# A change to a kernel

A Trainium2 kernel in Tile. Each change is traced through the code before it is run; then its result is given, and at the end why.

## The inputs

From the reference program:

~~~python
D_MODEL = 1024
BATCH = 1
SEQ = 128
DEPTH = 2
DEC_BATCH = 1
DEC_SEQ = 1024
PAST_LEN = 128
GRID_W = 64
ROPE_BASE = 10000.0
EPS = 1e-6
BLK = 128
WINDOW = 128
NEG_INF = -1e30
N_AB = (DEPTH + 1) // 2
N_C = DEPTH // 2
A_HEADS = 8
A_KV_HEADS = 2
A_GROUP = A_HEADS // A_KV_HEADS
A_HEAD_DIM = 64
A_WIDTH = A_HEADS * A_HEAD_DIM
A_KV_WIDTH = A_KV_HEADS * A_HEAD_DIM
A_SCALE = A_HEAD_DIM ** -0.5
SSD_HEADS = 16
SSD_HEAD_DIM = 64
SSD_INNER = SSD_HEADS * SSD_HEAD_DIM
SSD_GROUPS = 2
SSD_STATE = 64
CONV_K = 5
CONV_CH = SSD_INNER + 2 * SSD_GROUPS * SSD_STATE
CHUNK = 128
AB_IN = 2 * A_WIDTH + 2 * A_KV_WIDTH + SSD_INNER + CONV_CH + 2 * SSD_HEADS
AB_OUT_IN = A_WIDTH + SSD_INNER
MLA_HEADS = 16
MLA_NOPE = 64
MLA_ROPE = 32
MLA_V = 64
Q_LORA = 256
KV_LORA = 128
MLA_WIDTH = MLA_HEADS * MLA_V
MLA_IN = Q_LORA + KV_LORA + MLA_ROPE + MLA_WIDTH
MLA_SCALE = (MLA_NOPE + MLA_ROPE) ** -0.5
kernel_name = "hybrid_swa_ssd_mla_prefix_dit_step"
~~~

The reference program's inputs, by name, type and shape:

~~~text
x_prompt: float32 [1, 128, 1024]
x_sample: float32 [1, 1024, 1024]
cache_a_k: float32 [1, 1, 128, 2, 64]
cache_a_v: float32 [1, 1, 128, 2, 64]
state_ssd_fwd: float32 [1, 1, 16, 64, 64]
state_ssd_bwd: float32 [1, 1, 16, 64, 64]
cache_mla_ckv: float32 [1, 1, 128, 128]
cache_mla_kpe: float32 [1, 1, 128, 32]
c: float32 [1, 1024]
c_ctx: float32 [1024]
ada_w: float32 [2, 1024, 3072]
ada_b: float32 [2, 3072]
norm_w: float32 [2, 1024]
ab_w_in: float32 [1, 1024, 3616]
ab_sink: float32 [1, 8]
ab_conv_w: float32 [1, 5, 1280]
ab_conv_b: float32 [1, 1280]
ab_dt_bias: float32 [1, 2, 16]
ab_a_log: float32 [1, 2, 16]
ab_d_skip: float32 [1, 16]
ab_gnorm_w: float32 [1, 1024]
ab_w_out: float32 [1, 1536, 1024]
mla_w_in: float32 [1, 1024, 1440]
mla_q_norm_w: float32 [1, 256]
mla_kv_norm_w: float32 [1, 128]
mla_w_uq: float32 [1, 256, 1536]
mla_w_ukv: float32 [1, 128, 2048]
mla_w_out: float32 [1, 1024, 1024]
final_norm_w: float32 [1024]
~~~

## The kernel

This version passes the check below. Parts that the changes do not touch are left out, as marked.

~~~python
import math
from contextlib import ExitStack
from functools import partial
from itertools import chain, cycle
import numpy as np
import concourse.bass as bass
import concourse.tile as tile
from concourse import mybir
from concourse._compat import with_exitstack
F32 = mybir.dt.float32
F32R = mybir.dt.float32r
AF = mybir.ActivationFunctionType
# ... lines 13 to 15 left out
DRAM = bass.MemoryType.DRAM
D = 1024
NL = 1024
NP = 128
T = NL + NP
NT = T // 128
# ... lines 22 to 28 stand in the diff
GRID_W = 64
ROPE_BASE = 10000.0
SCALE_A = 64 ** -0.5
SCALE_M = 96 ** -0.5
def rope_tables(dim):
    row = np.repeat(np.arange(NL // GRID_W), GRID_W).astype(np.float32)
    col = np.tile(np.arange(GRID_W), NL // GRID_W).astype(np.float32)
    nf = dim // 4
    inv = (np.float32(1.0) / (np.float32(ROPE_BASE) ** (np.arange(nf, dtype=np.float32) / np.float32(nf)))).astype(np.float32)
# ... lines 38 to 40 left out
    sign = np.concatenate([-np.ones(nf), np.ones(nf)] * 2).astype(np.float32)
    cos = np.ones((T, dim), np.float32)
    sin = np.zeros((T, dim), np.float32)
# ... lines 44 to 46 left out
def shape_constants():
    i = np.arange(128)
    ident = np.eye(128, dtype=np.float32)
    upper = (i[:, None] <= i[None, :]).astype(np.float32)
    lower = (i[:, None] >= i[None, :]).astype(np.float32)
    after = (i[:, None] > i[None, :]).astype(np.float32)
    before = (i[:, None] < i[None, :]).astype(np.float32)
    tri = np.stack([upper, lower, after, before, np.ones((128, 128), np.float32)], axis=1)
    c0, s0 = rope_tables(64)
# ... lines 56 to 70 left out
class Segment:
    def __init__(self, name, cols):
        self.name, self.cols, self.free = name, cols, [(0, cols)]
        self.tile = self.dtype = None
    def take(self, n, right):
        n = (n + 7) // 8 * 8
        spans = [f for f in self.free if f[1] - f[0] >= n]
        if not spans:
            return None
        f = spans[-1] if right else spans[0]
        at = f[1] - n if right else f[0]
        self.free.remove(f)
        self.free += [x for x in ((f[0], at), (at + n, f[1])) if x[0] < x[1]]
        self.free.sort()
        return self, at, at + n
    def give(self, a, b):
        out = []
        for a, b in sorted(self.free + [(a, b)]):
            if out and out[-1][1] == a:
                out[-1] = (out[-1][0], b)
            else:
# ... lines 92 to 101 stand in the diff
        s = self.segs[name]
        assert s.free == [(0, s.cols)], (name, s.free)
        if s.dtype != dtype:
# ... lines 105 to 111 stand in the diff
                if got:
                    return got
        assert False, (n, dtype, at, {k: v.free for k, v in self.segs.items()})
class Space:
    def __init__(self, mem, right=False):
        self.mem, self.right, self.rings = mem, right, {}
    def tile(self, shape, dtype, tag=None, name=None, bufs=1, at=None):
        n = int(np.prod(shape[1:]))
        key = tag or name
        if key not in self.rings:
            self.rings[key] = [[self.mem.take(n, dtype, at, self.right) for _ in range(bufs)], 0]
        spans, turn = self.rings[key]
        self.rings[key][1] += 1
        s, a, b = spans[turn % len(spans)]
        assert n <= b - a, key
        v = s.tile[0:shape[0], a:a + n]
        if dtype != s.dtype:
            v = v.bitcast(dtype)
        if len(shape) > 2:
            d = "abcde"[:len(shape) - 1]
            v = v.rearrange(f"p ({' '.join(d)}) -> p {' '.join(d)}", **dict(zip(d[1:], shape[2:])))
        return v
    def reserve(self, key, n, bufs, at=None, dtype=F32):
        assert key not in self.rings, key
        self.rings[key] = [[self.mem.take(n, dtype, at, self.right) for _ in range(bufs)], 0]
    def widen(self, *keys):
# ... lines 138 to 144 stand in the diff
            assert turn % len(spans) == turn % (len(spans) - 1) == 0
            s, a, b = spans.pop()
            s.give(a, b)
    def drop(self, *keys):
        for k in keys:
            for s, a, b in self.rings.pop(k)[0]:
                s.give(a, b)
    def close(self):
        self.drop(*list(self.rings))
    def __enter__(self):
        return self
    def __exit__(self, *a):
        self.close()
class Steps:
    def __init__(self):
        self.now, self.due, self.last = 0, {}, {}
    def after(self, n, f, *a):
        self.due.setdefault(self.now + n, []).append(partial(f, *a))
    def behind(self, n, f, *a):
        self.last.setdefault(self.now + n, []).append(partial(f, *a))
    def tick(self):
        self.now += 1
        for due in (self.due, self.last):
            for f in due.pop(self.now, ()):
# ... lines 169 to 172 left out
def bcast_rows(ap, n):
    return ap.unsqueeze(0).broadcast_to([n] + list(ap.shape))
@with_exitstack
def hybrid_trunk(ctx: ExitStack, tc: tile.TileContext, I, O, dbg=None, stage=99):
    nc = tc.nc
    pe, act, dve, pool, dma = nc.tensor, nc.scalar, nc.vector, nc.gpsimd, nc.sync
# ... lines 179 to 185 stand in the diff
        return t
    def scratch(name, shape):
        return dr.tile(shape, F32, tag=name, name=name)
    def psum(tag, name):
        return ps.tile([128, 512], F32, tag=tag, name=name, bufs=2)
    def split(hi, lo, src, scale=None, lo_eng=None):
        lo_eng = lo_eng or dve
        if scale is None:
            act.copy(hi, src)
# ... lines 195 to 198 left out
    def mm3(out, ah, al, bh, bl, first, last):
        pe.matmul(out, ah, bh, start=first, stop=False)
        pe.matmul(out, ah, bl, start=False, stop=False)
        pe.matmul(out, al, bh, start=False, stop=last)
    ident = const("ident", [128, 128], I["k_ident"])
    sels = {n: const(f"sel{n}", [n + 1, 2], I["k_sel"][4 - n:5]) for n in (2, 4)}
    vecs = cp.tile([128, 96], F32, tag="vecs", name="vecs")
    shift = cp.tile([128, 2, KT, 2], F32, tag="shift", name="shift")
    scl = cp.tile([128, 2, KT, 2], F32, tag="scl", name="scl")
    cond32 = cp.tile([128, KT, 2], F32, tag="cond32", name="cond32")
    condT = cp.tile([128, KT, 4], F32R, tag="condT", name="condT")
    dts = cp.tile([128, NT, 32], F32, tag="dts", name="dts")
    normw = vecs[:, 0:16].rearrange("p (l k) -> p l k", l=2)
    gate_d = scratch("gate_d", [2, 2, D])
    qs_d = scratch("qs_d", [NT, 2, 128, 512])
    qm_d = scratch("qm_d", [NT, 2, 65, 512])
    es_d = scratch("es_d", [NT, 8, 128])
    den_d = scratch("den_d", [NT, 8, 128])
    rd_d = scratch("rd_d", [NT, 8, 128])
# ... lines 218 to 224 stand in the diff
    cum_d = scratch("cum_d", [W16, 2, 128])
    H_d = scratch("H_d", [NLT, 128, D])
    x1_d = scratch("x1_d", [T, D])
    h1_d = scratch("h1_d", [KT, 128, T])
    g1_d = scratch("g1_d", [KT, 128, T])
    o1_d = scratch("o1_d", [KT, 128, T])
# ... lines 231 to 237 stand in the diff
        raw = raw.rearrange("p (k n) -> p k n", k=shape[1])
        dma.dma_start(raw, src)
        return raw
    def slab(src, c0, n=256, scale=None, rows=(0, KT), sp=None, bufs=2, lo_eng=None):
        k0, k1 = rows
        sp = sp or wp
        wh = sp.tile([128, k1 - k0, n], F32R, tag="wh", name="wh", bufs=bufs)
        wl = sp.tile([128, k1 - k0, n], F32R, tag="wl", name="wl", bufs=bufs)
        v = src.rearrange("(k p) n -> p k n", p=128)
        kc = 512 // n
        for k in range(0, k1 - k0, kc):
            raw = raw_block([128, kc, n], v[:, k0 + k:k0 + k + kc, c0:c0 + n])
            split(wh[:, k:k + kc], wl[:, k:k + kc], raw, scale, lo_eng)
        return wh, wl
    def condition():
        with Space(mem) as p:
# ... lines 254 to 256 left out
            th = p.tile([16, 128], F32, name="th")
            act.activation(th, cin, AF.Tanh, scale=0.5)
# ... lines 259 to 261 left out
            full = cond32
            dve.tensor_scalar(full, pt[:, 0:16].rearrange("p (j k) -> p k j", j=2), 0.5, None, ALU.mult)
            split(condT[:, :, 0:2], condT[:, :, 2:4], full)
# ... lines 265 to 272 left out
            pt = psum("tr", "pt")
            pe.transpose(pt[:, 0:96], vrow, ident[0:96, 0:96])
            dve.tensor_copy(vecs, pt[:, 0:96])
            dve.tensor_scalar(vecs[:, 16:76], vecs[:, 16:76], 0.5, None, ALU.mult)
    def modulation(sp, l, j, parts):
        c0 = j * 256
        n = 4 if parts else 2
        rows = cp.tile([5, 256], F32, tag="rows", name="rows", bufs=2)[0:n + 1]
        dma.dma_start(rows[n:n + 1], I["ada_b"][l:l + 1, c0:c0 + 256])
# ... lines 282 to 291 stand in the diff
                    raw = raw_block([128, 2, 256], v[:, k:k + 2, c0:c0 + 256], sp)
                pe.matmul(acc[0:2, 0:256], cond32[:, k], raw[:, k % 2], start=(k == 0), stop=(k == KT - 1))
        act.copy(rows[0:n], acc[0:n, 0:256])
        sel = sels[n]
        cg, ks = j // 4, slice((j % 4) * 2, (j % 4) * 2 + 2)
        if cg < 2:
            pt = psum("tr", "pt")
            for k in range(2):
                pe.matmul(pt[:, 2 * k:2 * k + 2], rows[:, k * 128:(k + 1) * 128], sel, start=True, stop=True)
# ... lines 301 to 303 left out
            else:
                dve.scalar_tensor_tensor(scl[:, l, ks], pv, 1.0, normw[:, l, ks].unsqueeze(2).broadcast_to([128, 2, 2]), ALU.add, ALU.mult)
        else:
            pt = psum("tr", "pt")
            pe.matmul(pt[0:2, 0:256], sel, rows, start=True, stop=True)
            gs = cp.tile([2, 256], F32, tag="gs", name="gs", bufs=1)
            act.copy(gs, pt[0:2, 0:256])
            dma.dma_start(gate_d[l, :, c0 - 2 * D:c0 - 2 * D + 256], gs)
    later = [(0, 8 + j) for j in range(4)] + [(1, j) for j in range(12)]
    def some_modulation(sp, n=1):
        for _ in range(n):
            if later:
                modulation(sp, *later.pop(0), True)
    def rstd_of(p, ssq, n, width):
        r = p.tile([128, width], F32, tag="rstd", name="rstd", bufs=4)
        pool.tensor_scalar(r, ssq, 1.0 / n, EPS, ALU.mult, ALU.add)
        half = p.tile([128, width], F32, tag="rhalf", name="rhalf", bufs=4)
# ... lines 321 to 328 left out
    def weave(main, n_main, aux, n_aux):
        done = 0
        for i, _ in enumerate(main):
            while done < n_aux and done * n_main < n_aux * (i + 1):
                next(aux, None)
                done += 1
        for _ in aux:
            pass
# ... lines 337 to 339 left out
    def transposed(sp, name):
        return [[sp.tile([128, KT, CH], F32R, name=f"{name}{i}{c}") for i in range(2)] for c in range(NCH)]
    condition()
    hp = Space(mem, right=True)
    hT = transposed(hp, "h")
    with Space(mem) as p:
        xh = p.tile([128, NT, D], F32, name="xh", at="G")
        for t in range(NT):
# ... lines 348 to 351 left out
            ssq = p.tile([128, 1], F32, tag="ssq", name="ssq", bufs=4)
# ... lines 353 to 370 left out
    w0 = I["ab_w_in"][0]
    NB = NT + 1
    CACHE = NT
# ... lines 374 to 381 left out
        acc = psum("mm", "acc")
# ... lines 383 to 386 left out
    with Space(mem) as p:
# ... lines 388 to 395 left out
        def rope_tok(p, out, src, t, heads, bufs=2):
# ... lines 397 to 425 left out
        with Space(mem) as wk:
# ... lines 427 to 431 left out
            wh = wk.tile([128, KT, 288], F32R, name="wkvh")
            wl = wk.tile([128, KT, 288], F32R, name="wkvl")
# ... lines 434 to 457 left out
        def query_tile(qp, kv, t, w):
# ... lines 459 to 477 left out
            else:
# ... lines 479 to 481 left out
                for j in range(4):
# ... lines 483 to 485 left out
                    junk = qp.tile([128, 512], F32, tag="junk", name="junk", bufs=2)
# ... lines 487 to 500 left out
            act.copy(erow, pt[0:4, 128:256])
            dma.dma_start(qm_d[t, kv, 64].rearrange("(h n) -> h n", h=4), mrow.bitcast(F32))
            dma.dma_start(es_d[t, kv * 4:kv * 4 + 4], erow)
        def zproj(zp, w):
            for q in range(4):
                for t in range(NT):
                    acc = tok_proj(t, w, 256)
                    th = zp.tile([128, 256], F32, tag="zth", name="zth", bufs=3)
                    act.activation(th, acc, AF.Tanh)
                    dve.scalar_tensor_tensor(th, th, 1.0, acc, ALU.add, ALU.mult)
                    dma.dma_start(z_d[t * 128:(t + 1) * 128, q * 256:(q + 1) * 256], th)
                    if t == 6 and q < 3:
                        wn = zw(q + 1)
                    yield
                w = wn
        with Space(mem) as qp:
            wp.widen("wh", "wl")
            weave(queries(qp, wq), 18, zproj(qp, wz), 36)
        wp.narrow("wh", "wl")
    if stage <= 2:
# ... lines 521 to 531 stand in the diff
        tri = p.tile([128, 5, 128], F32, name="tri")
        dma.dma_start(tri, I["k_tri"])
        alog = p.tile([128, 32], F32, name="alog")
        dma.dma_start(alog, bcast_rows(I["ab_a_log"].rearrange("o a h -> (o a h)"), 128))
        act.activation(alog, alog, AF.Exp)
# ... lines 537 to 544 left out
        dve.tensor_scalar(sv, e, 2.0, None, ALU.add)
# ... lines 546 to 549 left out
        for n in (13, 11, 9, 7, 5, 3):
            dve.scalar_tensor_tensor(po, po, 1.0 / n, s2, ALU.add, ALU.mult)
# ... lines 552 to 588 left out
    def fm_proj(w, b, hT, c):
        acc = psum("mm", "acc")
        ws = slice(b * 128, (b + 1) * 128)
        for k in range(KT):
            mm3(acc[:, 0:CH], w[0][:, k, ws], w[1][:, k, ws], hT[c][0][:, k], hT[c][1][:, k], k == 0, k == KT - 1)
        return acc[:, 0:CH]
    def silu_of(sp, acc):
        th = sp.tile([128, CH], F32, tag="gth", name="gth", bufs=2)
# ... lines 597 to 599 left out
    def attention0(p):
# ... lines 601 to 604 left out
        for t in range(NT):
            tok = slice(t * 128, (t + 1) * 128)
            for kv in range(2):
# ... lines 608 to 611 left out
                if t == NLT:
                    blocks = [(t, None)]
                else:
                    blocks = [(t, None), (CACHE, None)]
# ... lines 616 to 620 left out
                for n, (kb, msk) in enumerate(blocks):
# ... lines 622 to 627 left out
                    ph = p.tile([128, 512], F32R, tag="ph", name="ph", bufs=2)
                    pl = p.tile([128, 512], F32R, tag="pl", name="pl", bufs=1)
                    act.activation(pf, sc, AF.Exp, scale=SCALE_A)
                    act.activation(ph, sc, AF.Exp, scale=SCALE_A)
                    (pool if n % 2 else dve).tensor_tensor(pl, pf, ph.bitcast(F32), ALU.subtract)
                    vh = VH[:, kb, kv]
                    pe.matmul(acc[0:65], vh, ph, start=(n == 0), stop=False)
                    pe.matmul(acc[0:64], VL[:, kb, kv], ph, start=False, stop=False)
                    pe.matmul(acc[0:65], vh, pl, start=False, stop=(n == len(blocks) - 1))
                o = p.tile([65, 512], F32, tag="o", name="o", bufs=2)
                act.copy(o, acc[0:65])
                dma.dma_start(den_d[t, kv * 4:kv * 4 + 4].rearrange("(o h) n -> o (h n)", o=1), o[64:65])
                ov = o[0:64].rearrange("p (pr par n) -> p par pr n", pr=2, par=2)
                for par in range(2):
                    dma.dma_start(o_d[kv * 2:kv * 2 + 2, par * 64:(par + 1) * 64, tok].rearrange("k p n -> p k n"), ov[:, par])
                yield
            dn = p.tile([64, 16], F32, tag="dn", name="dn", bufs=2)
            en = p.tile([64, 16], F32, tag="en", name="en", bufs=2)
            flat = lambda a: a[t].rearrange("s n -> (s n)").rearrange("(p c) -> p c", c=16)
            dma.dma_start(dn, flat(den_d))
            dma.dma_start(en, flat(es_d))
            dve.tensor_tensor(dn, dn, en, ALU.add)
# ... lines 650 to 655 stand in the diff
        pool.memset(ub[:, 0:2], 0.0)
        pool.memset(ub[:, NL + 2:NL + 4], 0.0)
        pool.memset(ub[:, T + 4:T + 6], 0.0)
        def evac(c, acc):
            if c < 2:
                act.copy(ub[:, 2 + c * CH:2 + (c + 1) * CH], acc)
            else:
# ... lines 663 to 679 stand in the diff
                    dve.scalar_tensor_tensor(u, ub[:, j:j + W], tap(j), u, ALU.mult, ALU.add)
                act.activation(th, u, AF.Tanh)
                dve.scalar_tensor_tensor(th, th, 1.0, u, ALU.add, ALU.mult)
                at = lambda t: (t * 128 if t < NLT else NL + 2)
                if fb >= 8:
# ... lines 685 to 708 stand in the diff
            if next(cv, StopIteration) is StopIteration and all(done):
                break
        p.close()
        for tag in ("ot", "rb", "gth"):
# ... lines 713 to 721 stand in the diff
    wo_todo = [(k, q) for q in range(2) for k in range(12)]
    def out_weights(n):
        for k, q in wo_todo[:n]:
            wh = op5.tile([128, 512], F32R, name=f"woh{k}{q}")
            wl = op5.tile([128, 512], F32R, name=f"wol{k}{q}")
            raw = raw_block([128, 1, 512], wo[k * 128:(k + 1) * 128, q * 512:(q + 1) * 512].unsqueeze(1))
# ... lines 728 to 733 stand in the diff
            cols = slice(c * CH, (c + 1) * CH)
            for b in range(4):
                ot = p.tile([128, CH], F32, tag="ot", name="ot", bufs=2)
                rb = p.tile([128, 3, 128], F32, tag="rb", name="rb", bufs=1)
                dma.dma_start(ot, o_d[b, :, cols])
                for par in range(2):
                    dma.dma_start(rb[par * 64:(par + 1) * 64], bcast_rows(rd_d[c * 3:c * 3 + 3, b * 2 + par], 64))
                pool.tensor_tensor(ot, ot, rb.rearrange("p t n -> p (t n)"), ALU.mult)
                th = silu_of(p, fm_proj(ws[b // 2], b % 2, hT, c))
                dve.tensor_tensor(th, th, ot, ALU.mult)
                dma.dma_start(a_d[b, :, cols], th)
                yield
            hp.drop(f"h0{c}", f"h1{c}")
# ... lines 747 to 776 stand in the diff
            if c < NLT:
                for d in range(2):
                    off = psum("pre", "off")
                    ds = slice(d * 64, (d + 1) * 64)
                    pe.matmul(off, BC[ds, 1, g], H[ds, cs], start=True, stop=True)
                    t = p.tile([128, 512], F32, tag="rt", name="off", bufs=2)
                    dve.tensor_tensor(heads(t), heads(off), ex[:, d, c * 16 + g * 8:c * 16 + g * 8 + 8].unsqueeze(2).broadcast_to([128, 8, 64]), ALU.mult)
                    pool.tensor_tensor(y[:, cs], y[:, cs], t, ALU.add)
# ... lines 785 to 791 stand in the diff
                    pool.affine_select(cu[:, :, d], cu[:, :, d], [[0, 4], [s, 128]], ALU.is_ge, NEG, base=0, channel_multiplier=-s)
                    for j in range(4):
                        act.activation(cu[:, j, d], cu[:, j, d], AF.Exp, bias=nb[:, d, h0 + j:h0 + j + 1])
                m = cu[:, :, 0]
                dve.tensor_tensor(m, m, cu[:, :, 1], ALU.add)
                dve.tensor_tensor(m, m, G[:, g].unsqueeze(1).broadcast_to([128, 4, 128]), ALU.mult)
                for j in range(4):
                    hc = (u * 4 + j) * 64
                    pe.matmul(acc[:, hc:hc + 64], m[:, j], xs[:, g * 512 + hc:g * 512 + hc + 64], start=(u == 0 and j == 0), stop=(u == 1 and j == 3))
# ... lines 801 to 808 stand in the diff
        for q in range(2):
            pt = psum("tr", "pt")
            for j in range(4):
# ... lines 812 to 902 stand in the diff
    def norm_T(p, l, cond, xh, tok):
        for q in range(2):
# ... lines 905 to 911 stand in the diff
            dma.dma_start(h1_d[q * 4:q * 4 + 4, :, tok].rearrange("k p n -> p k n"), full)
    def residual(p, half, acc, x, gate):
        cs = slice(half * 512, (half + 1) * 512)
        tmp = p.tile([128, 512], F32, tag="rt", name="rt", bufs=2)
        dve.tensor_tensor(tmp, acc, gate[:, cs], ALU.mult)
        pool.tensor_tensor(x[:, cs], x[:, cs], tmp, ALU.add)
    def load_gate(p, l, cond):
        g = p.tile([128, D], F32, tag="gate", name="gate", bufs=1)
        dma.dma_start(g, bcast_rows(gate_d[l, cond], 128))
        return g
    def project_out(p, sp, t, sT, gate):
        tok = slice(t * 128, (t + 1) * 128)
        at = sp.tile([128, 2, 4, 128], F32R, tag="at", name="at", bufs=2)
        raw = p.tile([128, 4, 128], F32, tag="ar", name="ar", bufs=2)
        dma.dma_start(raw, a_d[:, :, tok].rearrange("k p n -> p k n"))
        split(at[:, 0], at[:, 1], raw)
        x = p.tile([128, D], F32, tag="x", name="x", bufs=2)
        dma.dma_start(x, I["x_sample"][0, tok] if t < NLT else I["x_prompt"][0])
        for q in range(2):
            acc = psum("mm", "acc")
            for k in range(12):
                h, l = (at[:, 0, k], at[:, 1, k]) if k < 4 else (sT[:, 0, k - 4], sT[:, 1, k - 4])
                mm3(acc, h, l, *wos[k, q], k == 0, k == 11)
            residual(p, q, acc, x, gate)
        dma.dma_start(x1_d[tok], x)
        ssq = p.tile([128, 1], F32, tag="ssq", name="ssq", bufs=4)
        xn = p.tile([128, D], F32, tag="xn", name="xn", bufs=1)
        act.activation(xn, x, AF.Square, accum_out=ssq)
# ... lines 940 to 949 stand in the diff
            if c is not None:
                sT = sTs[c] if c in sTs else scan_out(p, op5, c)
            if prev is not None:
                project_out(p, op5, prev[0], prev[1], gate)
                if prev[0] == NLT:
                    gate = load_gate(p, 0, 0)
            prev = (c, sT)
    lp.close()
    if stage <= 5:
        dbg("X", x1_d, h1_d)
        return
    mem.set("G", F32R)
    w1 = I["mla_w_in"][0]
    op5.drop(*[f"wo{h}{k}0" for h in "hl" for k in range(12)])
    wms = [Space(mem) for _ in range(4)]
    wm = [slab(w1, 0, 416, rows=(2 * i, 2 * i + 2), sp=wms[i], bufs=1) for i in range(4)]
    op5.close()
    cqp = Space(mem)
    cqh = cqp.tile([128, 2, T], F32R, name="cqh", at="R")
    cql = cqp.tile([128, 2, T], F32R, name="cql", at="R")
# ... lines 970 to 975 left out
    with Space(mem) as p:
        order = [NLT] + list(range(NLT))
# ... lines 978 to 999 left out
        for t in order:
            tok = slice(t * 128, (t + 1) * 128)
# ... lines 1002 to 1006 left out
            for k in range(KT):
                wh, wl = wm[k // 2]
                mm3(acc[:, 0:416], hh[:, k], hl[:, k], wh[:, k % 2], wl[:, k % 2], k == 0, k == KT - 1)
            sq = p.tile([128, 256], F32, tag="sq", name="sq", bufs=2)
            ssq = p.tile([128, 2], F32, tag="ssq", name="ssq", bufs=3)
# ... lines 1012 to 1033 left out
        for sp in wms:
# ... lines 1035 to 1049 left out
    NKT = NK // 128
    KCH = ((0, 512), (512, 512), (1024, 256))
    NSET = 4
    p7, p7a = Space(mem), Space(mem, right=True)
    AK, BK, AQ, BQ = [], [], [], []
    for i in range(NSET):
        AK.append(p7.tile([97, NK], F32R, name=f"AK{i}"))
        BK.append(p7.tile([96, NK], F32R, name=f"BK{i}"))
        AQ.append(p7.tile([97, T], F32R, name=f"AQ{i}"))
        BQ.append(p7.tile([96, T], F32R, name=f"BQ{i}"))
# ... lines 1060 to 1068 left out
    after = steps.after
# ... lines 1070 to 1075 left out
    def until(n):
        t = steps.now + n
        while steps.now < t:
            yield "wait"
    def quad_weights(Q):
        hs = slice(Q * 4, Q * 4 + 4)
# ... lines 1082 to 1087 left out
            raw = p7a.tile([128, 512], F32, tag=("th", "tl")[k], name="wqr")[:, 0:384].rearrange("p (h d) -> p h d", h=4)
# ... lines 1089 to 1103 left out
        after(3, split, kh.rearrange(v, h=4), kl.rearrange(v, h=4), kr.rearrange("p h (a d) -> p h a d", a=2))
# ... lines 1105 to 1111 left out
        acc = spare("acc")
# ... lines 1113 to 1115 left out
    def quad_rope(Q):
        qh, ql, _, _ = quads[Q][0]
# ... lines 1118 to 1132 left out
    def quad_values(Q):
        kh, kl = quads[Q][0][2:]
        tiles = quads[Q][2]
        for pr in range(2):
            tiles.append(p7.tile([128, NKT, 2, 128], F32R, tag="vv", name="vv", bufs=3, at="G"))
# ... lines 1138 to 1145 left out
    def place(Q, pr, acc, dh, dl, cols):
        for a in range(2):
            s, rows = (4 * Q + 2 * pr + a) % NSET, slice(a * 64, (a + 1) * 64)
# ... lines 1149 to 1152 left out
        acc = spare("acc")
# ... lines 1154 to 1160 left out
    def operands(pair):
# ... lines 1162 to 1166 left out
        qh, ql, _, _ = quads[Q][0]
# ... lines 1168 to 1171 left out
    def head_max(h):
# ... lines 1173 to 1188 left out
        for t0, n in ((0, 4), (4, 4), (NLT, 1)):
            pm = p7.tile([128, 4, 3], F32, tag="pm", name="pm", bufs=3)
            spans = [(NL + 128, 128)] if t0 == NLT else [(c * CH, CH) for c in range(3)]
# ... lines 1192 to 1201 left out
    def head_main(h, op, chunks=CHUNKS):
        s, a = h % NSET, h % 2
        for q0, n, kts in chunks:
# ... lines 1205 to 1207 left out
            first = None
            for i, kt in enumerate(kts):
# ... lines 1210 to 1218 left out
                ph = p7.tile([128, 512], F32R, tag="ph", name="ph", bufs=3)[:, 0:n]
# ... lines 1220 to 1240 left out
                first = pf
# ... lines 1242 to 1278 left out
    def final_weights():
        for q in range(2):
            for k in range(KT):
                wh = p8.tile([128, 512], F32R, name=f"w8h{q}{k}")
                wl = p8.tile([128, 512], F32R, name=f"w8l{q}{k}")
# ... lines 1284 to 1294 left out
    def spread(n_main, *aux):
        done = [0] * len(aux)
        for i in range(n_main):
            for k, (g, n) in enumerate(aux):
                while done[k] * n_main < n * (i + 1) and taken.count(steps.now) < 3 and next(g, None) != "wait":
                    done[k] += 1
            yield
        for g, _ in aux:
# ... lines 1303 to 1306 left out
        for _ in stream:
            steps.tick()
    p8 = Space(mem, right=True)
    for pair in range(8):
# ... lines 1311 to 1313 left out
        if pair < 7:
            late.append((head_max(2 * pair + 2), NMAX))
            Q = pair // 2 + 1
# ... lines 1317 to 1341 left out
    with Space(mem) as p:
        for t in range(NT):
            tok = slice(t * 128, (t + 1) * 128)
# ... lines 1345 to 1358 left out
            ssq = p.tile([128, 1], F32, tag="ssq", name="ssq", bufs=4)
# ... lines 1360 to 1372 left out
def kernel(**inputs):
# ... lines 1374 to 1376 left out
    arrays, I, O = {}, {}, {}
    named = {name: np.ascontiguousarray(inputs[name]) for name in _INS}
    named.update(shape_constants())
    for name, a in named.items():
        a = np.ascontiguousarray(a)
        arrays[f"in_{name}_dram"] = a
        I[name] = nc.dram_tensor(f"in_{name}_dram", a.shape, mybir.dt.from_np(a.dtype), kind="ExternalInput").ap()
    for i, (name, shape) in enumerate(_OUTS):
        O[name] = nc.dram_tensor(f"out_{i}_dram", shape, F32, kind="ExternalOutput").ap()
# ... lines 1386 to 1389 left out
~~~

## The check

Each version is built for the chip and then run in the instruction-level simulator with its race detector on. The run must end, and the outputs must be finite and agree with the reference within bounds. A version can fail by a data race, a semaphore race, a deadlock, NaN or inf, wrong values, a read of memory that it has not written, or a refusal by the build. The simulator fills memory that was never written with NaN and refuses most reads of bytes that still belong to an earlier tile. Tile gives a tile its slot at its first write; tiles of one tag take their slots in the order in which the code first writes them, while other ready work may be reordered; a deadlock over slots is found when the kernel is built.

## Change 1, to the kernel above

~~~diff
--- before.py
+++ after.py
@@ -22,7 +22,7 @@
 NLT = NL // 128
 KT = D // 128
 CH = 384
-R_COLS, G_COLS, F_COLS = 31232, 11168, 9400
+R_COLS, S_COLS, G_COLS, F_COLS = 27136, 4352, 11168, 9144
 NCH = T // CH
 EPS = 1e-6
 NEG = -1e30
@@ -92,10 +92,11 @@
                 out.append((a, b))
         self.free = out
 class Memory:
-    def __init__(self, pool, R, G, F):
+    def __init__(self, pool, R, S, G, F):
         self.pool = pool
-        self.segs = {n: Segment(n, c) for n, c in (("R", R), ("G", G), ("F", F))}
+        self.segs = {n: Segment(n, c) for n, c in (("R", R), ("S", S), ("G", G), ("F", F))}
         self.set("R", F32R)
+        self.set("S", F32R)
         self.set("G", F32)
         self.set("F", F32)
     def set(self, name, dtype):
@@ -105,7 +106,7 @@
             s.dtype = dtype
             s.tile = self.pool.tile([128, s.cols], dtype, tag=f"arena{name}", name=f"arena{name}")
     def take(self, n, dtype, at, right):
-        for name in at or ("RGF" if dtype == F32R else "FGR"):
+        for name in at or ("RSGF" if dtype == F32R else "FSGR"):
             s = self.segs[name]
             if at or s.dtype == dtype:
                 got = s.take(n, right)
@@ -138,7 +139,7 @@
         for k in keys:
             spans = self.rings[k][0]
             s, a, b = spans[0]
-            spans.append(self.mem.take(b - a, None, s.name, self.right))
+            spans.append(self.mem.take(b - a, s.dtype, None, self.right))
     def narrow(self, *keys):
         for k in keys:
             spans, turn = self.rings[k]
@@ -179,7 +180,7 @@
     cp = ctx.enter_context(tc.tile_pool(name="const", bufs=1))
     ps = ctx.enter_context(tc.tile_pool(name="ps", bufs=2, space=PSUM))
     dr = ctx.enter_context(tc.tile_pool(name="scratch", bufs=1, space=DRAM))
-    mem = Memory(cp, R_COLS, G_COLS, F_COLS)
+    mem = Memory(cp, R_COLS, S_COLS, G_COLS, F_COLS)
     def const(name, shape, src, dtype=F32):
         t = cp.tile(shape, dtype, tag=name, name=name)
         dma.dma_start(t, src)
@@ -218,7 +219,6 @@
     o_d = scratch("o_d", [4, 128, T])
     a_d = scratch("a_d", [4, 128, T])
     xs_d = scratch("xs_d", [T, D])
-    bt_d = scratch("bt_d", [T, 128])
     bc_d = scratch("bc_d", [2, 128, T])
     z_d = scratch("z_d", [T, D])
     W16 = NT * 16
@@ -231,7 +231,7 @@
     rd1_d = scratch("rd1_d", [16, T])
     NK = NL + 2 * 128
     kp_d = scratch("kp_d", [2, 32, NK])
-    WRB, NG = 4, 7
+    WRB = 4
     wp = Space(mem)
     def raw_block(shape, src, sp=None):
         raw = (sp or wp).tile([128, 512], F32, tag="wr", name="wr", bufs=WRB if sp else 3, at="F")[:, 0:int(np.prod(shape[1:]))]
@@ -282,10 +282,11 @@
         acc = psum("tr", "acc")
         v = I["ada_w"][l].rearrange("(k p) n -> p k n", p=128)
         if parts:
-            wh, wl = slab(I["ada_w"][l], c0, sp=sp, bufs=1)
             for k in range(KT):
-                pe.matmul(acc[0:4, 0:256], condT[:, k], wh[:, k], start=(k == 0), stop=False)
-                pe.matmul(acc[0:4, 0:256], condT[:, k], wl[:, k], start=False, stop=(k == KT - 1))
+                if k % 2 == 0:
+                    wh, wl = slab(I["ada_w"][l], c0, rows=(k, k + 2), sp=sp, bufs=2)
+                pe.matmul(acc[0:4, 0:256], condT[:, k], wh[:, k % 2], start=(k == 0), stop=False)
+                pe.matmul(acc[0:4, 0:256], condT[:, k], wl[:, k % 2], start=False, stop=(k == KT - 1))
         else:
             for k in range(KT):
                 if k % 2 == 0:
@@ -521,11 +522,11 @@
         dbg("KV", KH.bitcast(F32), KL.bitcast(F32), VH.bitcast(F32), VL.bitcast(F32), qm_d, es_d, dts)
         return
     lp = Space(mem, right=True)
-    wdt = lp.tile([128, 2, W16], F32, name="wdt", at="F")
-    decL = lp.tile([128, NLT, 16], F32, name="decL", at="F")
     nb = lp.tile([128, 2, W16], F32, name="nb", at="F")
     ex = lp.tile([128, 2, W16], F32, name="ex", at="F")
     dskip = lp.tile([128, 16], F32, name="dskip", at="F")
+    wdt = lp.tile([128, 2, W16], F32, name="wdt", at="F")
+    decL = lp.tile([128, NLT, 16], F32, name="decL", at="F")
     dma.dma_start(dskip, bcast_rows(I["ab_d_skip"][0], 128))
     def coefficients(p):
         N = NT * 32
@@ -650,6 +651,73 @@
             dve.reciprocal(dn, dn)
             dma.dma_start(flat(rd_d), dn)
             yield
+    def chunk_states(p, fb, xt, Bt):
+        g, h0 = slice(fb // 4 * 64, fb // 4 * 64 + 64), 2 * fb
+        hs = p.tile([128, 2, 64], F32, tag="hs", name="hs", bufs=2)
+        for d in range(2):
+            dma.dma_start(hs[:, d], I[("state_ssd_fwd", "state_ssd_bwd")[d]][0, 0, h0:h0 + 2].rearrange("h p n -> (h p) n"))
+        H = p.tile([128, NLT, 128], F32, tag="H", name="H")
+        by_head = lambda v: v.rearrange("p c (h e) -> p c h e", h=2)
+        yield
+        pt = psum("tr", "pt")
+        pe.transpose(pt[:, 0:128], hs.rearrange("p d n -> p (d n)"), ident)
+        act.copy(H[:, 0], pt[:, 0:128])
+        items = [(half, d, c0) for half in range(2) for d in range(2) for c0 in (4 * half, 4 * half + 2)] + [None]
+        xws, sts = {}, {}
+        first = lambda half, d: 1 if half == d else 5
+        def weigh(it):
+            xw = xws[it] = p.tile([128, 2, 128], F32, tag="xw", name="xw", bufs=4)
+            if it:
+                half, d, c0 = it
+                x = by_head(xt[:, c0:c0 + 2])
+                w = wdt[:, d, c0 * 16:(c0 + 2) * 16].rearrange("p (c h) -> p c h", h=16)[:, :, h0:h0 + 2]
+            else:
+                x = by_head(xt[:, NLT].unsqueeze(1).broadcast_to([128, 2, 128]))
+                w = wdt[:, :, NLT * 16 + h0:NLT * 16 + h0 + 2]
+            pool.tensor_tensor(by_head(xw), x, w.unsqueeze(3).broadcast_to([128, 2, 2, 64]), ALU.mult)
+        def product(it):
+            xw = xws.pop(it)
+            if it:
+                half, d, c0 = it
+                if c0 == 4 * half:
+                    sts[half, d] = psum("tr", "st")
+                st = sts[half, d]
+                for c in (c0, c0 + 1):
+                    i = (c if d == 0 else NLT - 1 - c) + 1
+                    if i < NLT:
+                        pe.matmul(st[0:64, (i - first(half, d)) * 128:(i - first(half, d) + 1) * 128], Bt[:, c, g], xw[:, c - c0], start=True, stop=True)
+            else:
+                st = sts[None] = psum("tr", "st")
+                for d in range(2):
+                    pe.matmul(st[:, d * 64:(d + 1) * 64], xw[:, d], Bt[:, NLT, g], start=True, stop=True)
+        def take(it):
+            if it is None:
+                so = p.tile([128, 2, 64], F32, tag="hs", name="so", bufs=2)
+                act.copy(so, sts[None][:, 0:128].rearrange("p (d n) -> p d n", d=2))
+                for d in range(2):
+                    dma.dma_start(O[("new_state_ssd_fwd", "new_state_ssd_bwd")[d]][0, 0, h0:h0 + 2].rearrange("h p n -> (h p) n"), so[:, d])
+            elif it[2] == 4 * it[0] + 2:
+                half, d, _ = it
+                i0 = first(half, d)
+                n = min(4, NLT - i0)
+                act.copy(H[d * 64:(d + 1) * 64, i0:i0 + n], sts[half, d][0:64, 0:n * 128].rearrange("p (i c) -> p i c", i=n))
+        lag = 1
+        for n in range(len(items) + lag + 1):
+            if n < len(items):
+                weigh(items[n])
+            if 0 <= n - lag < len(items):
+                product(items[n - lag])
+            if 0 <= n - lag - 1 < len(items):
+                take(items[n - lag - 1])
+            yield
+        for i in range(NLT - 1):
+            for h in range(2):
+                e = slice(h * 64, (h + 1) * 64)
+                dve.scalar_tensor_tensor(H[:, i + 1, e], H[:, i, e], decL[:, i, h0 + h:h0 + h + 1], H[:, i + 1, e], ALU.mult, ALU.add)
+        for d in range(2):
+            r = slice(d * 64, (d + 1) * 64)
+            dma.dma_start(H_d[:, r, fb * 128:(fb + 1) * 128].rearrange("i n c -> n i c"), H[r])
+        yield
     def convs(p):
         W = T + 2
         ub = p.tile([128, T + 6], F32, name="ub")
@@ -663,17 +731,23 @@
                 act.copy(ub[:, 2 + 2 * CH:2 + NL], acc[:, 0:NL - 2 * CH])
                 act.copy(ub[:, NL + 4:T + 4], acc[:, NL - 2 * CH:CH])
         order = (4, 0, 1, 2, 3)
-        ws = [slab(w0, 2304 + order[0] * 256)]
+        Bt = p.tile([128, NT, 128], F32, name="Bt")
+        beside = iter(())
+        blocks = [sb * 2 + b for sb in order for b in range(2)]
+        cw = lambda n: slab(w0, 2304 + blocks[n] * 128, 128, bufs=3)
+        ws = [cw(0), cw(1)]
         for n, sb in enumerate(order):
-            w = ws.pop()
-            if n < 4:
-                ws.append(slab(w0, 2304 + order[n + 1] * 256))
             for b in range(2):
+                w = ws.pop(0)
+                if 2 * n + b + 2 < 10:
+                    ws.append(cw(2 * n + b + 2))
                 for c in range(NCH):
-                    evac(c, fm_proj(w, b, hT, c))
+                    evac(c, fm_proj(w, 0, hT, c))
+                    for _ in range(4 + c):
+                        next(beside, None)
                 fb = sb * 2 + b
-                u = p.tile([128, W], F32, tag="cv", name="cu", bufs=2)
-                th = p.tile([128, W], F32, tag="cv", name="cth", bufs=2)
+                u = p.tile([128, W], F32, tag="cv", name="cu", bufs=3)
+                th = p.tile([128, W], F32, tag="cv", name="cth", bufs=3)
                 tap = lambda j: vecs[:, 16 + j * 10 + fb:17 + j * 10 + fb]
                 act.activation(u, ub[:, 0:W], AF.Identity, scale=tap(0), bias=vecs[:, 66 + fb:67 + fb])
                 for j in range(1, 5):
@@ -685,24 +759,26 @@
                     dma.dma_start(bc_d[fb - 8][:, 0:NL], th[:, 0:NL])
                     dma.dma_start(bc_d[fb - 8][:, NL:T], th[:, NL + 2:W])
                 if fb < 9:
-                    xt = p.tile([128, NT, 128], F32, tag="cv", name="xt", bufs=2)
-                    for t0, n in ((0, 4), (4, 4), (8, 1)):
+                    xt = p.tile([128, NT, 128], F32, tag="cv", name="xt", bufs=3) if fb < 8 else Bt
+                    for t0, nt in ((0, 4), (4, 4), (8, 1)):
                         pt = psum("tr", "pt")
-                        for i in range(n):
+                        for i in range(nt):
                             pe.transpose(pt[:, i * 128:(i + 1) * 128], th[:, at(t0 + i):at(t0 + i) + 128], ident)
-                        act.copy(xt[:, t0:t0 + n], pt[:, 0:n * 128].rearrange("p (t c) -> p t c", t=n))
+                        act.copy(xt[:, t0:t0 + nt], pt[:, 0:nt * 128].rearrange("p (t c) -> p t c", t=nt))
                     if fb < 8:
                         dma.dma_start(xs_d.rearrange("(t p) c -> p t c", p=128)[:, :, fb * 128:(fb + 1) * 128], xt)
-                    else:
-                        dma.dma_start(bt_d.rearrange("(t p) c -> p t c", p=128), xt)
-                some_modulation(p, 2 if n and b else 1)
+                        beside = chunk_states(p, fb, xt, Bt)
+                some_modulation(p, 2 if b and n < 2 else 1)
                 yield
+        yield from beside
     p4, p = Space(mem), Space(mem)
+    wp.drop("wh", "wl")
+    mem.set("S", F32)
     with Space(mem, right=True) as pa:
         cv = convs(p)
         at = attention0(pa)
-        p.reserve("wh", 2048, 1, "R")
-        p.reserve("wl", 2048, 1, "R")
+        p.reserve("wh", 512, 2, "R")
+        p.reserve("wl", 512, 2, "R")
         next(cv)
         while True:
             done = [next(at, StopIteration) is StopIteration for _ in range(3)]
@@ -713,9 +789,11 @@
             p4.reserve(tag, CH, 1 if tag == "rb" else 2, "F")
     kvp.close()
     if stage <= 3:
-        dbg("A", o_d, xs_d, bt_d, bc_d, z_d, cum_d)
+        dbg("A", o_d, xs_d, H_d, bc_d, z_d, cum_d)
         return
     mem.set("G", F32)
+    mem.set("S", F32R)
+    lp.drop("wdt", "decL")
     wo = I["ab_w_out"][0]
     op5 = Space(mem)
     wos = {}
@@ -728,6 +806,7 @@
             split(wh, wl, raw[:, 0], vecs[:, 72 + k:73 + k] if k >= 4 else None)
             wos[k, q] = wh, wl
         del wo_todo[:n]
+    wp.drop("wh", "wl")
     def gates0(p):
         ws = [slab(w0, 768 + j * 256, scale=0.5) for j in range(2)]
         for c in range(NCH):
@@ -747,30 +826,28 @@
             if c == NCH - 1:
                 wp.drop("wh", "wl")
             out_weights(6)
-    def load_xs(p, c, bufs, tag="xs"):
-        x = p.tile([128, D], F32, tag=tag, name="xs", bufs=bufs)
-        dma.dma_start(x, xs_d[c * 128:(c + 1) * 128])
-        return x
     heads = lambda v: v.rearrange("p (h d) -> p h d", d=64)
     sTs = {}
-    def scan_out(p, sp, c, bufs=2, xs=None):
+    def scan_out(p, sp, c):
         tok = slice(c * 128, (c + 1) * 128)
-        BC = p.tile([128, 2, 2, 128], F32, tag="BC", name="BC", bufs=bufs)
+        BC = p.tile([128, 2, 2, 128], F32, tag="BC", name="BC", bufs=2)
         for d in range(2):
             dma.dma_start(BC[d * 64:(d + 1) * 64, 1], bc_d[1, :, tok].rearrange("(g n) t -> n g t", g=2))
         dma.dma_start(BC[0:64, 0], bc_d[0, :, tok].rearrange("(g n) t -> n g t", g=2))
         Gp = psum("pre", "Gp")
         for g in range(2):
             pe.matmul(Gp[:, g * 128:(g + 1) * 128], BC[0:64, 0, g], BC[0:64, 1, g], start=True, stop=True)
-        G = p.tile([128, 2, 128], F32, tag="G", name="G", bufs=bufs)
+        G = p.tile([128, 2, 128], F32, tag="G", name="G", bufs=2)
         act.copy(G, Gp[:, 0:256].rearrange("p (g n) -> p g n", g=2))
-        xs = load_xs(p, c, 2) if xs is None else xs
-        zs = p.tile([128, D], F32, tag="zs", name="zs", bufs=bufs)
+        xs = p.tile([128, D], F32, tag="xs", name="xs", bufs=2)
+        dma.dma_start(xs, xs_d[tok])
+        zs = p.tile([128, D], F32, tag="zs", name="zs", bufs=2)
         dma.dma_start(zs, z_d[tok])
         if c < NLT:
-            H = p.tile([128, D], F32, tag="Hc", name="Hc", bufs=bufs)
-            dma.dma_start(H, H_d[c])
-        y = p.tile([128, D], F32, tag="y", name="y", bufs=bufs)
+            H = p.tile([128, D], F32, tag="Hc", name="Hc", bufs=2)
+            dma.dma_start(H[0:64], H_d[c, 0:64])
+            dma.dma_start(H[64:128], H_d[NLT - 1 - c, 64:128])
+        y = p.tile([128, D], F32, tag="y", name="y", bufs=2)
         pool.tensor_tensor(heads(y), heads(xs), dskip.unsqueeze(2).broadcast_to([128, 16, 64]), ALU.mult)
         for g in range(2):
             cs = slice(g * 512, (g + 1) * 512)
@@ -785,7 +862,7 @@
             acc = psum("o" if c < NLT else "pre", "yacc")
             for u in range(2):
                 h0 = c * 16 + g * 8 + u * 4
-                cu = p.tile([128, 4, 2, 128], F32, tag="cu", name="cu", bufs=bufs)
+                cu = p.tile([128, 4, 2, 128], F32, tag="cu", name="cu", bufs=2)
                 dma.dma_start(cu, bcast_rows(cum_d[h0:h0 + 4], 128))
                 for d in range(2):
                     s = 1 - 2 * d
@@ -801,8 +878,7 @@
             dve.tensor_tensor(y[:, cs], acc, y[:, cs], ALU.add)
             dve.tensor_tensor(y[:, cs], y[:, cs], zs[:, cs], ALU.mult)
         ssq = p.tile([128, 1], F32, tag="ssq", name="ssq", bufs=4)
-        junk = zs if c < NLT else p.tile([128, D], F32, tag="cu", name="junk")
-        act.activation(junk, y, AF.Square, accum_out=ssq)
+        act.activation(zs, y, AF.Square, accum_out=ssq)
         r = rstd_of(p, ssq, D, 1)
         dve.tensor_scalar(y, y, r, None, ALU.mult)
         sT = sp.tile([128, 2, KT, 128], F32R, tag="sT", name="sT", bufs=2)
@@ -812,91 +888,17 @@
                 pe.transpose(pt[:, j * 128:(j + 1) * 128], y[:, (q * 4 + j) * 128:(q * 4 + j + 1) * 128], ident)
             split(sT[:, 0, q * 4:q * 4 + 4], sT[:, 1, q * 4:q * 4 + 4], pt.rearrange("p (k n) -> p k n", k=4))
         return sT
-    def states(p):
-        def weighted(x, d, c, g):
-            xw = p.tile([128, 512], F32, tag=f"xw{d}", name=f"xw{d}", bufs=2)
-            w = wdt[:, d, c * 16 + g * 8:c * 16 + g * 8 + 8].unsqueeze(2).broadcast_to([128, 8, 64])
-            (dve, pool)[d].tensor_tensor(heads(xw), heads(x[:, g * 512:(g + 1) * 512]), w, ALU.mult)
-            return xw
-        made = []
-        def padded(c):
-            b = p.tile([128, 2, 192], F32, tag="bp", name="bp", bufs=2)
-            if len(made) < 2:
-                pool.memset(b, 0.0)
-            made.append(c)
-            dma.dma_start(b[:, :, 64:128], bt_d[c * 128:(c + 1) * 128].rearrange("p (g n) -> p g n", g=2))
-            return b
-        with Space(mem) as ph:
-            hs = ph.tile([128, 8, 2, 64], F32, name="hs")
-            for d in range(2):
-                dma.dma_start(hs[:, :, d], I[("state_ssd_fwd", "state_ssd_bwd")[d]][0, 0].rearrange("(j h) p n -> (h p) j n", h=2))
-            H = p.tile([128, D], F32, tag="H", name="H0", bufs=3)
-            for q in range(2):
-                pt = psum("tr", "pt")
-                for j in range(4):
-                    pe.transpose(pt[:, j * 128:(j + 1) * 128], hs[:, q * 4 + j].rearrange("p d n -> p (d n)"), ident)
-                dve.tensor_copy(H[:, q * 512:(q + 1) * 512], pt)
-        own = {}
-        def part(i):
-            if i not in own:
-                own[i] = p.tile([128, D], F32, tag="H" if i < NLT // 2 else f"own{i}", name="own", bufs=3 if i < NLT // 2 else 1)
-            return own[i]
-        def contribution(c):
-            x = load_xs(p, c, 2)
-            Bc = padded(c)
-            for g in range(2):
-                st = psum("o", "st")
-                cs = slice(g * 512, (g + 1) * 512)
-                for d in range(2):
-                    pe.matmul(st, Bc[:, g, (1 - d) * 64:(3 - d) * 64], weighted(x, d, c, g), start=(d == 0), stop=(d == 1))
-                if c < NLT - 1:
-                    act.copy(part(c)[0:64, cs], st[0:64])
-                if c > 0:
-                    act.copy(part(NLT - 1 - c)[64:128, cs], st[64:128])
-        def context():
-            for key, n in (("xc", D), ("zs", D), ("BC", 512)):
-                p.reserve(key, n, 1, "R")
-            x = load_xs(p, NLT, 1, "xc")
-            Bc = padded(NLT)
-            for d in range(2):
-                st = psum("o", "st")
-                for g in range(2):
-                    xw = weighted(x, d, NLT, g)
-                    for j in range(4):
-                        at = g * 256 + j * 64
-                        pe.matmul(st[:, at:at + 64], xw[:, j * 128:(j + 1) * 128], Bc[:, g, 64:128], start=True, stop=True)
-                so = p.tile([128, 8, 64], F32, tag="so", name="so", bufs=1)
-                act.copy(so, st.rearrange("p (j n) -> p j n", n=64))
-                dma.dma_start(O[("new_state_ssd_fwd", "new_state_ssd_bwd")[d]][0, 0].rearrange("(j h) p n -> (h p) j n", h=2), so)
-            yield
-            sTs[NLT] = scan_out(p, op5, NLT, 1, x)
-            p.drop("so", "xc", "zs", "y", "cu", "BC", "G")
-            yield
-        def step(i, H):
-            dma.dma_start(H_d[i, 0:64], H[0:64])
-            dma.dma_start(H_d[NLT - 1 - i, 64:128], H[64:128])
-            if i < NLT - 1:
-                t = p.tile([128, D], F32, tag="Ht", name="Ht", bufs=1)
-                dve.tensor_tensor(t.rearrange("p (h d) -> p h d", h=16), H.rearrange("p (h d) -> p h d", h=16),
-                                  decL[:, i].unsqueeze(2).broadcast_to([128, 16, 64]), ALU.mult)
-                dve.tensor_tensor(own[i], own[i], t, ALU.add)
-                return own[i]
-        op5.reserve("sT", 2 * D, 1, "R", F32R)
-        for key, n, bufs in (("xs", D, 2), ("xw0", 512, 2), ("xw1", 512, 2), ("Ht", D, 1), ("own6", D, 1)):
-            p.reserve(key, n, bufs)
-        yield from context()
-        for i in range(NLT // 2):
-            for c in (i, NLT - 1 - i):
-                contribution(c)
-                yield
-            H = step(i, H)
-        for i in range(NLT // 2, NLT):
-            H = step(i, H)
+    p5 = Space(mem)
+    p5.reserve("xn", D, 1, "G")
+    op5.reserve("sT", 2 * D, 2, None, F32R)
+    def first_outputs():
+        for c in (NLT, 0):
+            sTs[c] = scan_out(p5, op5, c)
             yield
     for _ in range(3):
         wp.widen("wr")
     with p4 as p:
-        weave(gates0(p), NG, states(p), 15)
+        weave(gates0(p), 12, first_outputs(), 3)
     if stage <= 4:
         dbg("S", a_d, H_d, cum_d, ex, nb)
         return
@@ -905,7 +907,7 @@
             pt = psum("tr", "pt")
             for j in range(4):
                 pe.transpose(pt[:, j * 128:(j + 1) * 128], xh[:, (q * 4 + j) * 128:(q * 4 + j + 1) * 128], ident)
-            full = p.tile([128, 4, 128], F32, tag="nf", name="nf", bufs=2)
+            full = p.tile([128, 4, 128], F32, tag="nf", name="nf", bufs=1)
             bc = lambda v: v[:, l, q * 4:q * 4 + 4, cond].unsqueeze(2).broadcast_to([128, 4, 128])
             dve.tensor_tensor(full, pt.rearrange("p (k n) -> p k n", k=4), bc(scl), ALU.mult)
             dve.tensor_tensor(full, full, bc(shift), ALU.add)
@@ -940,10 +942,9 @@
         r = rstd_of(p, ssq, D, 1)
         dve.tensor_scalar(xn, x, r, None, ALU.mult)
         norm_T(p, 1, 0 if t < NLT else 1, xn, tok)
-    op5.widen("sT")
     out_weights(len(wo_todo))
     wp.drop("wr")
-    with Space(mem) as p:
+    with p5 as p:
         gate = load_gate(p, 0, 1)
         prev = None
         for c in [NLT] + list(range(NLT)) + [None]:
~~~

### Trace

**Step 1. The hunks in order.**
- Constants: R shrinks 31232→27136, S 4352 is new, F 9400→9144.
- `Memory`/`take`: segment S joins, with order "RSGF" for F32R and "FSGR" for F32.
- `widen` takes space anywhere of the ring's dtype.
- `bt_d` and `NG` go.
- `modulation`: two-row slabs, `bufs=2`.
- `lp`: `wdt`, `decL` move last.
- `chunk_states` is new: tags hs, H, xw and PSUM tag "tr".
- `convs`: 128-column slabs, `Bt`, cv ring of 3, `beside`, a new modulation count.
- Around it: two `wp.drop`, S set to F32 and then back.
- `scan_out`: fixed bufs, new `H_d` indexing.
- `states` is replaced by `first_outputs` in `p5`; `nf` drops to one buffer; `op5.widen("sT")` goes.

**Step 2. Arena totals.** Old: 31232+11168+9400 = 51800 columns. New: 27136+4352+11168+9144 = 51800. SBUF use by the arenas is unchanged.

**Step 3. Is S free at both `mem.set` calls?** `hT` is six tiles of 3072 = 18432, taken at R's right, leaving 8704. Wide wh/wl may lie in S, but `narrow` and then `wp.drop("wh", "wl")` return them before `mem.set("S", F32)`. Could `kvp` be in S? In the old code R had 12800 left and the conv phase took 8192+4096 of it, so `kvp` had to be placed elsewhere explicitly. Before the return to F32R, `p.close()`, the exit of `pa` and `kvp.close()` have run; p4 reserves at "F". Both asserts hold on what is printed. The exact order of allocations inside the `wk` phase is left out.

**Step 4. R in the conv phase.** `p.reserve("wh", 512, 2, "R")` and wl: 2048. `cw` slabs are 8·128 = 1024, three each: 6144. 8704−2048−6144 = 512. Old: 12800−4096−8192 = 512. Attention's F32R buffers see the same remainder.

**Step 5. F32 in the conv phase.** F minus lp (1008) minus wr (1536) leaves 6600, plus S 4352. Needs: ub 1160, Bt 1152, cv 3480, hs 256, H 1024, xw 1024 = 8096. That leaves 2856 for attention, against 3376 before. Attention's full list is left out, so the sum cannot be formed. The printed `o` takes 1024.

**Step 6. Does `beside` finish before it is replaced?** Items: 8 + None = 9. The loop runs 9+1+1 = 11 trips, plus the first and last yields: 13. Each block calls next 4+5+6 = 15 times. All 13 yields pass before the next `chunk_states` is made, and the last one drains by `yield from beside`. The previous xt is read in these calls, before the new u and th are taken.

**Step 7. PSUM tag "tr".** In trip n, `product(n-1)` may first-write a new st before `take(n-2)` copies the old one. That is two tiles on two buffers. The copy depends on the old st's matmuls and on earlier uses of the buffer it writes, not on the new st, so no cycle forms. Between the `next(beside)` calls only `fm_proj` (tag mm) runs, so no third "tr" tile lands between them.

**Step 8. State indices.** half 0, d 0: c 0..3, i 1..4, first 1, columns 0..3. half 0, d 1: i = 8,7,6,5; 8 is skipped, first 5, columns 2,1,0, and n = min(4,3) = 3. half 1, d 0: i 5..7, columns 0..2. half 1, d 1: i = 4,3,2,1, first 1. Every copied column was written, and H rows 1..7 are filled in both halves. Each matmul is a lone start/stop on disjoint columns; the Trainium skill's PSUM page says a start clears bits, not data, so earlier columns survive. Act copies 64 partitions from 0 to 64, a quadrant-aligned start.

**Step 9. Shapes.** The `wdt` view is [128,2,2], broadcast to [128,2,2,64], matching `by_head`. For the context, `wdt[:, :, 128+h0:...]` uses d as the first dimension, and `product(None)` gives [(h p), n], the output's layout. `fb // 4` picks the group for heads 2fb, 2fb+1. Bt is written at fb 8, the first block, before any reader. `pool.tensor_tensor` touches SBUF only.

**Step 10. `H_d`.** The writer stores step i at `H_d[i]` for both halves; the reader takes `H_d[c, 0:64]` and `H_d[NLT - 1 - c, 64:128]`. The old writer mirrored the second half instead. The pair is consistent. The recurrence with `decL[:, i, ...]` is the old one; `lp.drop` comes after its last reader. `coefficients` sits ahead of this phase, though its call is in left-out lines.

**Step 11. Modulation count.** The old inner `for t0, n` overwrote n with 1, so fb 9 also did two: 15 calls. New: 10 + 2 = 12 (n = 0, 1 with b = 1). `later` has 16 entries. Old code already left at least one for callers outside `convs`; whether those take four is in left-out lines. If they took fewer, `gate_d[1]` would be partly unwritten. This stays open.

**Step 12. Output phase, R and S.** sT takes R 0–4096; gate slabs take wh R 4096–8192 and wl S 0–4096. Each drop of h0c/h1c frees 6144 and `out_weights(6)` takes 6144. After the last drop, the six remaining pairs take R 10752–14848, R 26624–27136 and S 0–1536. `at` (2×1024) then finds S 1536–4352. Fits.

**Step 13. Output phase, F32.** F: 9144−592−3072−1920 = 3560. G: 11168−1024 (xn) = 10144. BC 1024, G 512 and one xs go to F, leaving 1000. The second xs, zs, y, cu and Hc take 9216 of G, leaving 928. The statistics take about 96 of F and rt takes 512 in each. It fits by about 400 columns in each, if F is not fragmented. After p4 and wr go, gate, ar, x and nf (4608) have 5384 in F.

**Step 14. sT ring and weave.** NLT takes slot 0, chunk 0 slot 1. Chunk 1 reuses slot 0 at its `scan_out`, after `project_out` for NLT in the trip before. `weave(..., 12, ..., 3)` calls `first_outputs` at i = 0, 4, 8, and `xs_d`, `z_d` and `H_d` are written by then. Arena views are tracked by dependencies in program order.

**Step 15. Weighing.** No printed line gives a fault. Open points are the modulation count (an unwritten gate, G) and space in left-out phases (H). The riskiest new access is the `H_d` read with the mirrored index, closed by `dma.dma_start(H[64:128], H_d[NLT - 1 - c, 64:128])` against the step-ordered write. The count of 12 would be exact if four calls stand elsewhere. The forecast is a pass.

Verdict before the run: it passes the check (chance of passing: 76 in 100).

### Result

The version passed the check.

## Why change 1 passed

A near version produced NaN or inf:

~~~text
NonfiniteError: H_d_91 has 57344 nan elements, 87.5%
~~~

From that version to this one (the hunks that bear on the fault; 3 others are left out):

~~~diff
--- before.py
+++ after.py
@@ -667,5 +667,5 @@
         first = lambda half, d: 1 if half == d else 5
         def weigh(it):
-            xw = xws[it] = p.tile([128, 2, 128], F32, tag="xw", name="xw", bufs=3)
+            xw = xws[it] = p.tile([128, 2, 128], F32, tag="xw", name="xw", bufs=4)
             if it:
                 half, d, c0 = it
@@ -702,5 +702,5 @@
                 n = min(4, NLT - i0)
                 act.copy(H[d * 64:(d + 1) * 64, i0:i0 + n], sts[half, d][0:64, 0:n * 128].rearrange("p (i c) -> p i c", i=n))
-        lag = 5
+        lag = 1
         for n in range(len(items) + lag + 1):
             if n < len(items):
@@ -734,17 +734,19 @@
         Bt = p.tile([128, NT, 128], F32, name="Bt")
         beside = iter(())
-        ws = [slab(w0, 2304 + order[0] * 256)]
+        blocks = [sb * 2 + b for sb in order for b in range(2)]
+        cw = lambda n: slab(w0, 2304 + blocks[n] * 128, 128, bufs=3)
+        ws = [cw(0), cw(1)]
         for n, sb in enumerate(order):
-            w = ws.pop()
-            if n < 4:
-                ws.append(slab(w0, 2304 + order[n + 1] * 256))
             for b in range(2):
+                w = ws.pop(0)
+                if 2 * n + b + 2 < 10:
+                    ws.append(cw(2 * n + b + 2))
                 for c in range(NCH):
-                    evac(c, fm_proj(w, b, hT, c))
+                    evac(c, fm_proj(w, 0, hT, c))
                     for _ in range(4 + c):
                         next(beside, None)
                 fb = sb * 2 + b
-                u = p.tile([128, W], F32, tag="cv", name="cu", bufs=2)
-                th = p.tile([128, W], F32, tag="cv", name="cth", bufs=2)
+                u = p.tile([128, W], F32, tag="cv", name="cu", bufs=3)
+                th = p.tile([128, W], F32, tag="cv", name="cth", bufs=3)
                 tap = lambda j: vecs[:, 16 + j * 10 + fb:17 + j * 10 + fb]
                 act.activation(u, ub[:, 0:W], AF.Identity, scale=tap(0), bias=vecs[:, 66 + fb:67 + fb])
@@ -758,17 +760,18 @@
                     dma.dma_start(bc_d[fb - 8][:, NL:T], th[:, NL + 2:W])
                 if fb < 9:
-                    xt = p.tile([128, NT, 128], F32, tag="cv", name="xt", bufs=2) if fb < 8 else Bt
-                    for t0, n in ((0, 4), (4, 4), (8, 1)):
+                    xt = p.tile([128, NT, 128], F32, tag="cv", name="xt", bufs=3) if fb < 8 else Bt
+                    for t0, nt in ((0, 4), (4, 4), (8, 1)):
                         pt = psum("tr", "pt")
-                        for i in range(n):
+                        for i in range(nt):
                             pe.transpose(pt[:, i * 128:(i + 1) * 128], th[:, at(t0 + i):at(t0 + i) + 128], ident)
-                        act.copy(xt[:, t0:t0 + n], pt[:, 0:n * 128].rearrange("p (t c) -> p t c", t=n))
+                        act.copy(xt[:, t0:t0 + nt], pt[:, 0:nt * 128].rearrange("p (t c) -> p t c", t=nt))
                     if fb < 8:
                         dma.dma_start(xs_d.rearrange("(t p) c -> p t c", p=128)[:, :, fb * 128:(fb + 1) * 128], xt)
                         beside = chunk_states(p, fb, xt, Bt)
-                some_modulation(p, 2 if n and b else 1)
+                some_modulation(p, 2 if b and n < 2 else 1)
                 yield
         yield from beside
     p4, p = Space(mem), Space(mem)
+    wp.drop("wh", "wl")
     mem.set("S", F32)
     with Space(mem, right=True) as pa:
~~~

The easiest break is `beside = chunk_states(p, fb, xt, Bt)`, which replaces the previous generator whether or not it has finished. `H_d` is written only in the generator's last part. Each block resumes it `4 + c` times for c = 0, 1, 2, so 15 times. With `lag = 1` the body has 1 + 11 + 1 = 13 yields, so it ends in time.

The near version has `lag = 5`: 1 + 15 + 1 = 17 yields. Fifteen resumptions reach trip 13, before the recurrence and the `H_d` DMAs. Blocks 0 to 6 are abandoned; only block 7 is drained by `yield from beside`. A read of `H_d[c, 0:64]` covers 64 × 1024 = 65536 elements, of which 7 × 128 × 64 = 57344 were never written: the message's 57344 and 87.5%. That it fires on this read is likely; the message names only the tensor. The simulator's NaN fill supplies the values. The deciding rule, that resumptions must reach the generator's end, comes from the code.

The near version also rewrites an `xw` slot (`bufs=3`) three trips after its write, while `product` reads it five trips after: finite wrong data (not run alone). At lag 1 with four slots the reader comes one trip later, before any reuse.

On a chip. No chip run of this version is shown, and a pass in the simulator leaves that open.

The trace in hindsight. The forecast was right. Step 6 decided it: nine items, 11 trips, 13 yields against 4 + 5 + 6 = 15 resumptions, exactly the count the near version misses. Step 15 called the mirrored `H_d` read the riskiest access, though the near failure lies in step 6's count. The trace did not test the `xw` ring against `lag`. Steps 3, 5 and 11 rested partly on left-out lines. The pass settles for this build that the space suffices, and that the four modulation calls not made in `convs` occur elsewhere.

To carry over. When a generator is advanced a fixed number of times per block and then replaced, count its yields, pipeline lag included, against those resumptions, and find which writes sit after the last one reached. Check each ring's depth against the same lag.
